# A change to a kernel

A Trainium2 kernel in Tile. Each change is traced through the code before it is run; then its result is given, and at the end why.

## The inputs

From the reference program:

~~~python
D_MODEL = 1024
BATCH = 1
SEQ = 1024
DEPTH = 2
DEC_BATCH = 8
DEC_SEQ = 4
PAST_LEN = 8192
PAGE_SIZE = 128
HEAD_DIM = 64
N_HEADS = D_MODEL // HEAD_DIM
N_GLA = (5 * N_HEADS) // 16
N_RET = (5 * N_HEADS) // 16
N_RWKV = N_HEADS - N_GLA - N_RET
MIX_WIDTH = N_HEADS * HEAD_DIM
RWKV_W = N_RWKV * HEAD_DIM
GLA_DK = HEAD_DIM // 2
GLA_K = N_GLA * GLA_DK
GLA_V = N_GLA * HEAD_DIM
RET_W = N_RET * HEAD_DIM
LORA_W = max(32, int(round(1.8 * D_MODEL ** 0.5 / 32)) * 32)
LORA_A = max(32, int(round(1.8 * D_MODEL ** 0.5 / 32)) * 32)
LORA_G = max(32, int(round(0.6 * D_MODEL ** 0.8 / 32)) * 32)
GLA_LORA = 16
GLA_GATE_NORM = 16.0
CHUNK = 64
D_FF = ((8 * D_MODEL // 3 + 127) // 128) * 128
CONV_W = 3
ALPHA = (2 * DEPTH) ** 0.25
BETA = (8 * DEPTH) ** -0.25
RWKV_GN_EPS = 64e-5
LN_EPS = 1e-5
RMS_EPS = 1e-6
ROPE_BASE = 10000.0
RWKV_SIZES = (RWKV_W, RWKV_W, RWKV_W, LORA_W, LORA_A, LORA_G)
RWKV_COLS = sum(RWKV_SIZES)
GLA_COLS = sum(GLA_SIZES)
~~~

The reference program's inputs, by name, type and shape:

~~~text
x_prompt: float32 [1, 1024, 1024]
x_sample: float32 [8, 4, 1024]
state_rwkv: float32 [2, 8, 6, 64, 64]
state_shift: float32 [2, 8, 1440]
state_gla: float32 [2, 8, 5, 32, 64]
state_ret: float32 [2, 8, 5, 64, 64]
state_conv: float32 [2, 8, 2, 5632]
w_in: float32 [2, 1024, 3696]
rwkv_mu: float32 [2, 1440]
rwkv_w0: float32 [2, 384]
rwkv_bw: float32 [2, 64, 384]
rwkv_a0: float32 [2, 384]
rwkv_ba: float32 [2, 64, 384]
rwkv_bg: float32 [2, 160, 384]
rwkv_kk: float32 [2, 384]
rwkv_ka: float32 [2, 384]
rwkv_rk: float32 [2, 6, 64]
rwkv_lnw: float32 [2, 384]
rwkv_lnb: float32 [2, 384]
gla_bgk: float32 [2, 16, 160]
gla_bgk_b: float32 [2, 160]
gla_norm_w: float32 [2, 64]
w_out: float32 [2, 1024, 1024]
ln1_g: float32 [2, 1024]
ln1_b: float32 [2, 1024]
ln2_g: float32 [2, 1024]
ln2_b: float32 [2, 1024]
ffn_up: float32 [2, 1024, 5632]
ffn_conv_w: float32 [2, 3, 5632]
ffn_conv_b: float32 [2, 5632]
ffn_down: float32 [2, 2816, 1024]
~~~

## The kernel

This version passes the check below. Parts that the changes do not touch are left out, as marked.

~~~python
import math
from contextlib import ExitStack
import numpy as np
import concourse.bass as bass
import concourse.tile as tile
from concourse import mybir
from concourse._compat import with_exitstack
F32 = mybir.dt.float32
F32R = mybir.dt.float32r
I32 = mybir.dt.int32
AF = mybir.ActivationFunctionType
ALU = mybir.AluOpType
PSUM = bass.MemoryType.PSUM
DRAM = bass.MemoryType.DRAM
P = 128
DEPTH = 2
D = 1024
KD = D // P
SEQ = 1024
NSEQ = 8
NSTEP = 4
NS = NSEQ * NSTEP
T = SEQ + NS
PAST = 8192
D_FF = 2816
NJ = D_FF // P
ALPHA = (2 * DEPTH) ** 0.25
NPAIR = 3
NA = 3 + 3 * NPAIR
GW = 320
LAG = 3
WBUFS = 5
EXPM05 = math.exp(-0.5)
NB = ((0, 384), (384, 384), (768, 288))
TT = [(t // 3, (t % 3) * P, P) for t in range(6)] + [(2, NS, P), (2, NS + P, P), (2, 0, NS)]
TS = 8
PP_MU, PP_W0, PP_A0, PP_KK, PP_KA, PP_RK = 0, 12, 15, 18, 21, 24
PP_LN = 27
PP_CV = 59
NPP = PP_CV + 4 * 2 * NJ
PB_LNW, PB_LNB, PB_GNW, PB_BGK = 0, 384, 768, 832
NPB = 992
CS = {}
# ... lines 44 to 50 left out
NCS = _off
@with_exitstack
def step_kernel(ctx: ExitStack, tc: tile.TileContext, xT, wA, wB, wO, wU, wD, pp, pb, lora, bg, bgk, shT, cvT, srw, sgl, srt,
                cst, rot, yT, o_rwp, o_shp, o_glp, o_rtp, o_cvp, o_rws, o_gls, o_rts, depth=DEPTH):
    nc = tc.nc
    V, A, G, TE = nc.vector, nc.scalar, nc.gpsimd, nc.tensor
    def pool(name, bufs=1, space=None, stack=ctx):
        kw = {} if space is None else {"space": space}
        return stack.enter_context(tc.tile_pool(name=name, bufs=bufs, reuse_waits="tile", **kw))
# ... lines 60 to 64 left out
    cs = cp.tile([P, NCS], F32, name="cs")
    nc.sync.dma_start(cs, cst)
    def C(name, rows=P, r0=0):
        o, w = CS[name]
        return cs[r0:r0 + rows, o:o + w]
    ident = C("id")
    def eps(i, rows=P):
        o = CS["eps"][0] + i
        return cs[:rows, o:o + 1]
    def split(dst_h, dst_l, src, le=None):
        A.copy(dst_h, src)
        (le or G).tensor_tensor(dst_l, src, dst_h.bitcast(F32), ALU.subtract)
    def weight(ap, k, c, per, name, pl=None, bufs=WBUFS):
        out = []
        for a in range(0, k, per):
            n = per * c
            raw = wp.tile([P, 640], F32, tag="wr", name=f"{name}r{a}", bufs=2)[:, :n]
            lo = (pl or wp).tile([P, 512 if pl else 640], F32R, tag="wl", name=f"{name}l{a}", bufs=bufs)[:, :n]
            h = (pl or wp).tile([P, 512 if pl else 640], F32R, tag="wh", name=f"{name}h{a}", bufs=bufs)[:, :n]
            nc.sync.dma_start(raw.rearrange("p (a b) -> p a b", a=per), ap[:, a:a + per])
            split(h, lo, raw)
            out += [(h[:, i * c:(i + 1) * c], lo[:, i * c:(i + 1) * c]) for i in range(per)]
        return out
    def rsqrt(pl, x, mul, add):
        r, n = x.shape
        v, y, t = (pl.tile([P, 12], F32, tag=f"nw{i}", name=f"nw{i}", bufs=2)[:r, :n] for i in range(3))
        V.tensor_scalar(v, x, mul, add, ALU.mult, ALU.add)
        V.tensor_scalar(t.bitcast(I32), v.bitcast(I32), 1, None, ALU.logical_shift_right)
        V.tensor_scalar(y.bitcast(I32), t.bitcast(I32), -1.0, float(0x5f3759df), ALU.mult, ALU.add)
        for _ in range(3):
            V.tensor_tensor(t, y, y, ALU.mult)
            V.scalar_tensor_tensor(t, t, -0.5, v, ALU.mult, ALU.mult)
            V.scalar_tensor_tensor(y, t, 1.5, y, ALU.add, ALU.mult)
        return y
    def mm3(ps, lh, ll, rh, rl, first, last):
        TE.matmul(ps, lh, rh, start=first, stop=False)
        TE.matmul(ps, lh, rl, start=False, stop=False)
        TE.matmul(ps, ll, rh, start=False, stop=last)
    def xtiles(what, n):
        w = NB[n][1]
        return (xp.tile([P, KD, w], F32R, tag=f"xh{n}", name=f"{what}h{n}"), xp.tile([P, KD, w], F32R, tag=f"xl{n}", name=f"{what}l{n}"))
    def gemm_ch(w, xs, n, name):
        ps = pg.tile([P, 512], F32, tag="g", name=name)[:, :NB[n][1]]
        xh, xl = xs[n]
        for k in range(KD):
            mm3(ps, w[k][0], w[k][1], xh[:, k], xl[:, k], k == 0, k == KD - 1)
        return ps
    def pmt(name):
        return pm.tile([P, 512], F32, tag="m", name=name)
    rkvd = dp.tile([4, P, NPAIR, T], F32, name="rkvd")
    shd = dp.tile([3, P, T], F32, name="shd")
    tokd = dp.tile([9, P, 7 * GW + 160], F32, name="tokd")
    ydram = dp.tile([9, P, 384], F32, name="ydram")
    xdram = dp.tile([KD, P, T], F32, name="xdram")
    xs = []
    with tc.tile_pool(name="x0", bufs=6, reuse_waits="tile") as x0:
        for n, (o, w) in enumerate(NB):
            hl = xtiles("x", n)
            for k in range(KD):
                raw = x0.tile([P, 384], F32, tag="t", name="x0t")[:, :w]
# ... lines 125 to 127 left out
    for l in range(depth):
        last = l == depth - 1
        lstk = ExitStack()
        lp = lstk.enter_context(tc.tile_pool(name=f"lp{l}", bufs=1, reuse_waits="tile"))
        ppt = lp.tile([P, NPP], F32, tag="ppt", name="ppt")
        nc.scalar.dma_start(ppt, pp[l])
        def pc(i, rows=P, r0=0):
            return ppt[r0:r0 + rows, i:i + 1]
        pbt = lp.tile([P, NPB], F32, name="pbt")
        nc.scalar.dma_start(pbt, pb[l].partition_broadcast(P))
        lneps = lp.tile([P, 1], F32, tag="lneps", name="lneps")
        G.memset(lneps, 1e-5)
        rstk = ExitStack()
        rp = rstk.enter_context(tc.tile_pool(name=f"rp{l}", bufs=1, reuse_waits="tile"))
        pz = rstk.enter_context(tc.tile_pool(name=f"pz{l}", bufs=1, space=PSUM, reuse_waits="tile"))
        pm = rstk.enter_context(tc.tile_pool(name=f"pm{l}", bufs=3, space=PSUM, reuse_waits="tile"))
        lorat = rp.tile([P, 384], F32, name="lorat")
        nc.scalar.dma_start(lorat, lora[l])
        bgt = rp.tile([P, 2, 384], F32, name="bgt")
        nc.scalar.dma_start(bgt[:, 0], bg[l, 0:P])
        nc.scalar.dma_start(bgt[:32, 1], bg[l, P:P + 32])
        bgkt = rp.tile([48, 160], F32, name="bgkt")
        nc.scalar.dma_start(bgkt[32:48], bgk[l])
        sht = rp.tile([P, NA, 8], F32, name="sht")
        nc.scalar.dma_start(sht, shT[l])
        nsh = rp.tile([P, NA, 9], F32, name="nsh")
        plast = rp.tile([P, NA], F32, name="plast")
        dv = rp.tile([P, 24], F32, name="dv")
# ... lines 156 to 159 left out
        rkc = rp.tile([P, NPAIR, 2], F32, name="rkc")
        for j in range(NPAIR):
            V.tensor_scalar(rkc[:, j], C("h2"), pc(PP_RK + j), None, ALU.mult)
        sts = [rp.tile([P, NPAIR, P], F32, tag=f"st{i}", name=f"st{i}") for i in range(2)]
        for t in sts:
            G.memset(t, 0.0)
        def dvc(i, rows=P, r0=0):
            return dv[r0:r0 + rows, i:i + 1]
        def shifted(ps, n, m, dst, rows=P):
            W = NB[n][1]
            t = rp.tile([P, 480], F32, tag="mixt", name="mixt", bufs=1)[:rows, :W]
# ... lines 171 to 188 left out
        def log_gates(n, t):
            tts = (3 * n, 3 * n + 1, 3 * n + 2) if n < 2 else (6, 7, TS)
            zp = pmt("zp")
            z = rp.tile([P, 480], F32, tag="rn", name="z").rearrange("p (i c) -> p i c", i=3)
            e = rp.tile([P, 480], F32, tag="mixt", name="e").rearrange("p (i c) -> p i c", i=3)
# ... lines 194 to 207 left out
        for m in range(NA):
            w = weight(wA[l, m], KD, P, 4, f"wA{m}")
            j, i = divmod(m - 3, 3)
            for n, (o, W) in enumerate(NB):
                ps = gemm_ch(w, xs, n, f"pa{m}_{n}")
                t = rp.tile([P, 384], F32, tag="mx", name="mx", bufs=2)[:, :W]
# ... lines 214 to 228 left out
                if i == 1:
                    sq = rp.tile([P, 480], F32, tag="mixt", name="sq")[:, :W]
# ... lines 231 to 233 left out
                    rn = rp.tile([P, 480], F32, tag="rn", name="rn")[:, :W]
# ... lines 235 to 242 left out
        def load_sh(s, i):
            s.sh[i] = rp.tile([P, NS + 256], F32, tag=f"sh{i}", name=f"sh{i}")[:, :s.W]
            s.load(s.sh[i][:P if i < 2 else 32], shd[i, :P if i < 2 else 32])
        def rwkv_load(b):
# ... lines 247 to 250 left out
            s.cols = (((0, 768, NS),) if b == 0 else ()) + ((s.o0, b * 256 + (NS if b == 3 else 0), 256),)
            def load(dst, src):
                for d, c, w in s.cols:
                    nc.sync.dma_start(dst[..., d:d + w], src[..., c:c + w])
# ... lines 255 to 257 left out
            s.v = rp.tile([P, NPAIR, NS + 256], F32, tag="v", name="v")[:, :, :s.W]
            load(s.v, rkvd[2])
            s.ra = rp.tile([P, NPAIR, 576], F32, tag="ra", name="ra", bufs=2)
            s.pt = rp.tile([P, NPAIR, 300], F32, tag="pt", name="pt", bufs=2)
            s.bn = rp.tile([P, 3, 6], F32, tag="bn", name="bn", bufs=2)
            return s
        def rwkv_prep(s, j):
            W = s.W
            def tmp(name, tag=None, w=NS + 256, bufs=1):
                return rp.tile([P, w], F32, tag=tag or name, name=name, bufs=bufs)[:, :W if w < 300 else w]
# ... lines 268 to 282 left out
            def dn(x, q):
                return x[:, q["d"]].rearrange("p (c t) -> p c t", c=q["g"])
# ... lines 285 to 289 left out
            L = tmp("L")
# ... lines 291 to 320 left out
        def pend(s, j, c):
            return s.pt[:, j, 40 + c * 65 + 64:40 + c * 65 + 65]
        def rwkv_v(s):
            s.gm = rp.tile([P, NPAIR, 1152], F32, tag="gm", name="gm")
            s.bkt = rp.tile([P, NPAIR, 640], F32, tag="bkt", name="bkt")
            s.sav = rp.tile([P, 4, 384], F32, tag="sav", name="sav")
            s.vt = rp.tile([P, 2, 384], F32, tag="vt", name="vt")
# ... lines 328 to 334 left out
            if s.e0:
                s.savs = rp.tile([64, 384], F32, tag="mx", name="savs", bufs=2)
                s.vts = rp.tile([P, 480], F32, tag="rn", name="vts")[:NS, 0:384].unsqueeze(1)
# ... lines 338 to 369 left out
        def rwkv_solve(s):
            ns = 48 + (6 if s.e0 else 0)
            gd = dp.tile([54, 32, 32], F32, tag="gd", name="gd", bufs=2)[:ns]
            ud = dp.tile([54, 32, 32], F32, tag="ud", name="ud", bufs=2)[:ns]
            def pieces(x):
                for j in range(NPAIR):
                    g3 = s.gm[:, j, P:].rearrange("p (c t) -> p c t", t=P)
                    for d in range(2):
                        q0 = (2 * j + d) * 8
                        yield g3[d * 32:(d + 1) * 32, :, 64 + d * 32:96 + d * 32], x[q0:q0 + 8].rearrange("q s t -> s q t")
                    if s.e0:
                        yield (s.gm[0:NS, j, 0:P].rearrange("p (h i t) -> p h i t", h=2, i=2)[:, :, 1],
                               x[48 + 2 * j:50 + 2 * j].rearrange("q s t -> s q t"))
            for g, x in pieces(gd):
                nc.sync.dma_start(x, g)
            S = rp.tile([54, 32, 32], F32, tag="S", name="S")[:ns]
            nc.sync.dma_start(S, gd)
            for i in range(1, 31):
                tm = rp.tile([54, 256], F32, tag="tm", name="tm")[:ns, :i * (31 - i)].rearrange("p (a b) -> p a b", a=i)
# ... lines 389 to 397 left out
            x11 = rp.tile([P, NPAIR, NS + 256], F32, tag="v", name="x11")
# ... lines 399 to 414 left out
        def rwkv_core(Cn, gmc, savc, state, update):
            C2, w = 2 * Cn, len(gmc) * P
            zy = pz.tile([P, 512], F32, tag="zy", name="zy")
# ... lines 418 to 421 left out
            zs = rp.tile([64, 384], F32, tag="zs", name="zs")[:Cn, :w]
            A.copy(zs, zy[Cn:C2, :w])
            sp = pz.tile([P, 512], F32, tag="su", name="sp")
# ... lines 425 to 431 left out
        def prompt_chunk(s, c, st, new, ysd):
# ... lines 433 to 435 left out
            def state(zy):
                for j in range(NPAIR):
                    TE.matmul(zy[:, j * P:(j + 1) * P], s.ra[:, j, 64 + c * P:64 + (c + 1) * P], st[:, j], start=j == 0, stop=False)
            def update():
                up = pz.tile([P, 512], F32, tag="su", name="up")
                for j in range(NPAIR):
                    for h in range(2):
                        hs = slice(h * 64, h * 64 + 64)
                        TE.matmul(up[hs, j * 64:(j + 1) * 64], s.bkt[:, j, P + c * P + h * 64:P + c * P + h * 64 + 64],
                                  savc[:, j * P + h * 64:j * P + h * 64 + 64], start=True, stop=True)
                for h in range(2):
                    hs = slice(h * 64, h * 64 + 64)
                    V.tensor_tensor(new[hs, :, hs], new[hs, :, hs], up[hs, 0:192].rearrange("p (j v) -> p j v", j=NPAIR), ALU.add)
            gmc = [s.gm[:, j, P + c * 256:P + (c + 1) * 256].rearrange("p (h t) -> p h t", h=2) for j in range(NPAIR)]
            A.copy(ysd, rwkv_core(64, gmc, savc, state, update))
        def sample_chunk(s, j, ysd):
            ss = rp.tile([P, 576], F32, tag="bk", name="ss", bufs=3)[:, :512].rearrange("p (b v) -> p b v", b=8)
            nc.scalar.dma_start(ss, srw[l, j])
            savc = s.savs[:, j * P:(j + 1) * P]
            def state(out):
                am = rp.tile([P, 2, 8, 2, NS], F32, tag="S", name="am")
                for h in range(2):
                    for i in range(2):
                        V.scalar_tensor_tensor(am[:, h, :, i], s.ra[:, j, i * NS:(i + 1) * NS].unsqueeze(1).to_broadcast([P, 8, NS]),
                                               C("h2")[:, h:h + 1], C("seq").rearrange("p (b t) -> p b t", b=8), ALU.mult, ALU.mult)
                for h in range(2):
                    for b in range(8):
                        TE.matmul(out[:64, h * 64:(h + 1) * 64], am[:, h, b].rearrange("p i t -> p (i t)"), ss[:, b],
                                  start=h == 0 and b == 0, stop=False)
            gmc = s.gm[:64, j, 0:P].rearrange("p (h t) -> p h t", h=2)
            A.copy(ysd, rwkv_core(NS, [gmc], savc, state, lambda: None))
            up = pz.tile([P, 512], F32, tag="su", name="ups")
            for h in range(2):
                hs = slice(h * 64, h * 64 + 64)
                sx = rp.tile([64, 8, 64], F32, tag="S", name="sx")
# ... lines 471 to 477 left out
        def rwkv_out(s, y, bv, bn, c0, rows, dst):
            ni = y.shape[1]
            mv = rp.tile([P, 2, 6, 2], F32, tag="gmv", name="gmv", bufs=2)[:rows, :ni]
            def hv(x):
                return x.rearrange("p i (h v) -> p (i h) v", v=64)
            def bc(x):
                return x.unsqueeze(2).to_broadcast([rows, 6 * ni, 64])
            def row(o):
                return pbt[:rows, o:o + 384].unsqueeze(1).to_broadcast([rows, ni, 384])
            for i in range(ni):
                for h in range(6):
                    st = rp.tile([P, 6], F32, tag="gst", name="gst", bufs=2)[:rows]
# ... lines 490 to 506 left out
        def rwkv_front(b):
            s = rwkv_load(b)
            s.bk = [rwkv_prep(s, j) for j in range(NPAIR)]
            return s
        def rwkv_mid(s):
            rwkv_v(s)
            for j in range(NPAIR):
                rwkv_g(s, j, s.bk[j])
            rwkv_solve(s)
# ... lines 516 to 518 left out
        for b in range(4):
            load_sh(s, 1)
            load_sh(s, 2)
            if s.e0:
                yss = rp.tile([P, 480], F32, tag="mixt", name="yss")[:NS, 0:384].unsqueeze(1)
# ... lines 524 to 526 left out
            ys = rp.tile([P, 2, 384], F32, tag="ys", name="ys")
# ... lines 528 to 535 left out
        for j in range(NPAIR):
            for h in range(2):
                hs = slice(h * 64, h * 64 + 64)
                nc.sync.dma_start(o_rwp[l, j, hs], sts[cur][hs, j, hs])
        for gi in range(7):
            w = weight(wB[l, gi], KD, GW, 2, f"wB{gi}")
            for tt, (n, o, rows) in enumerate(TT):
                ps = pg.tile([P, 512], F32, tag="g", name="gt")
                xh, xl = xs[n]
                for k in range(KD):
                    mm3(ps[:, 0:GW], xh[:, k, o:o + P], xl[:, k, o:o + P], w[k][0], w[k][1], k == 0, k == KD - 1)
                t = rp.tile([P, GW], F32, tag="ev", name="ev", bufs=2)[:rows]
                ps = ps[:rows, 0:GW]
                if gi in (2, 6):
                    A.activation(t, ps, AF.Tanh, scale=0.5)
                    V.scalar_tensor_tensor(t, t, 1.0, ps, ALU.add, ALU.mult)
                else:
                    A.copy(t, ps)
                nc.sync.dma_start(tokd[tt, :rows, gi * GW:(gi + 1) * GW], t)
        rstk.close()
        gstk = ExitStack()
        gp_ = gstk.enter_context(tc.tile_pool(name=f"gp{l}", bufs=1, reuse_waits="tile"))
        pm = gstk.enter_context(tc.tile_pool(name=f"pn{l}", bufs=5, space=PSUM, reuse_waits="tile"))
        class LayerNorm:
            def __init__(self, n, acc, pl, ps):
                W = NB[n][1]
                self.n, self.pl, self.acc, self.ps = n, pl, acc, ps
                self.s1 = pl.tile([P, 384], F32, tag="s1", name="s1", bufs=2)[:, :W]
                self.s2 = pl.tile([P, 384], F32, tag="s2", name="s2", bufs=2)[:, :W]
            def add(self, k):
                acc = self.acc
                if k == 0:
                    A.activation(self.s2, acc[0], AF.Square)
                    return
                sq = self.pl.tile([P, 384], F32, tag="sq", name="sq", bufs=1)[:, :NB[self.n][1]]
                A.activation(sq, acc[k], AF.Square)
                V.tensor_tensor(self.s1, acc[0] if k == 1 else self.s1, acc[k], ALU.add)
                G.tensor_tensor(self.s2, self.s2, sq, ALU.add)
            def finish(self, gcol, out_split, name):
                s1, s2 = self.s1, self.s2
                W = NB[self.n][1]
                mp1 = self.ps("lnm")[:, :W]
                mp2 = self.ps("lnv")[:, :W]
                TE.matmul(mp1, C("ones"), s1, start=True, stop=True)
                TE.matmul(mp2, C("ones"), s2, start=True, stop=True)
                A.copy(s1, mp1)
                A.activation(s2, mp1, AF.Square)
                V.tensor_tensor(s2, mp2, s2, ALU.subtract)
                A.activation(s2, s2, AF.Ln, bias=lneps)
                A.activation(s2, s2, AF.Exp, scale=-0.5)
                hl = xtiles(name, self.n) if out_split else None
                for k, a in enumerate(self.acc):
                    V.tensor_tensor(a, a, s1, ALU.subtract)
                    V.tensor_tensor(a, a, s2, ALU.mult)
                    A.activation(a, a, AF.Identity, scale=pc(gcol + k), bias=pc(gcol + 8 + k))
                    if out_split:
                        split(hl[0][:, k], hl[1][:, k], a)
                return hl
        def hv(x):
            return x.rearrange("p (h v) -> p h v", v=64)
        def finish(op, rows, dst, gate, nw):
            sq = gp_.tile([P, GW], F32, tag="rsq", name="rsq", bufs=1)[:rows]
            A.activation(sq, op, AF.Square)
            sm = gp_.tile([P, 5], F32, tag="rsm", name="rsm", bufs=2)[:rows]
            V.tensor_reduce(sm, hv(sq), mybir.AxisListType.X, ALU.add)
            sm = rsqrt(gp_, sm, 1.0 / 64, 1e-6)
            if nw:
                G.tensor_tensor(hv(gate), hv(gate), pbt[:rows, PB_GNW:PB_GNW + 64].unsqueeze(1).to_broadcast([rows, 5, 64]), ALU.mult)
            V.tensor_tensor(hv(dst), hv(op), sm.unsqueeze(2).to_broadcast([rows, 5, 64]), ALU.mult)
            V.scalar_tensor_tensor(dst, dst, 0.5, gate, ALU.mult, ALU.mult)
        sg = gp_.tile([P, 2, 64], F32, tag="sg", name="sg")
        G.memset(sg, 0.0)
        sr = gp_.tile([P, 3, 64], F32, tag="sr", name="sr")
        G.memset(sr, 0.0)
        seq = C("seq").rearrange("p (b t) -> p b t", b=8)
        def spread(v, h):
            vx = gp_.tile([NS, 8, 64], F32, tag="vx", name="vx", bufs=1)
            V.tensor_tensor(vx, v[:, h * 64:(h + 1) * 64].unsqueeze(1).to_broadcast([NS, 8, 64]),
                            C("row8", NS).unsqueeze(2).to_broadcast([NS, 8, 64]), ALU.mult)
            return vx.rearrange("p b v -> p (b v)")
        def gla(tt, dst):
            n, o, rows = TT[tt]
            smp = tt == TS
            tk = gp_.tile([P, 3, GW], F32, tag="tg", name="tg", bufs=2)[:rows]
            nc.sync.dma_start(tk, tokd[tt, :rows, 0:3 * GW].rearrange("p (i c) -> p i c", i=3))
            v, gt = tk[:, 0], tk[:, 2]
            lg = gp_.tile([P, 160], F32, tag="lg", name="lg", bufs=2)[:rows]
            nc.sync.dma_start(lg, tokd[tt, :rows, 7 * GW:])
            bp = pmt("bp")
            TE.matmul(bp[:rows, 0:160], C("tri_s" if smp else "tri", rows), lg, start=True, stop=True)
            nb = 8 if smp else 2
            ind = C("ind8" if smp else "ind2", rows)
            TE.matmul(bp[:, 256:256 + nb], lg[:, 0:P], ind, start=True, stop=True)
            TE.matmul(bp[:32, 288:288 + nb], lg[:, P:160], ind, start=True, stop=True)
            eb = gp_.tile([P, 2, 8], F32, tag="eb", name="eb", bufs=2)[:, :, :nb]
            A.activation(eb[:, 0], bp[:, 256:256 + nb], AF.Exp)
            A.activation(eb[:32, 1], bp[:32, 288:288 + nb], AF.Exp)
            E = gp_.tile([P, GW], F32, tag="E", name="E", bufs=1)[:rows]
            A.activation(E[:, 0:P], bp[:rows, 0:P], AF.Exp, bias=eps(2, rows))
            A.activation(E[:, P:2 * P], bp[:rows, 0:P], AF.Exp, scale=-1.0)
            A.activation(E[:, 256:288], bp[:rows, P:160], AF.Exp, bias=eps(2, rows))
            A.activation(E[:, 288:320], bp[:rows, P:160], AF.Exp, scale=-1.0)
            qk = tk[:, 1]
            V.tensor_tensor(qk, qk, E, ALU.mult)
            tp = pmt("gtp")
            TE.transpose(tp[:, 0:rows], qk[:, 0:P], ident[:rows, :rows])
            TE.transpose(tp[:, P:P + rows], qk[:, P:2 * P], ident[:rows, :rows])
            TE.matmul(tp[:64, 2 * P:2 * P + rows], qk[:, 256:320], ident[:rows, :rows], start=True, stop=True)
            qT = gp_.tile([P, 8, P], F32, tag="qT", name="qT", bufs=3)[:, :, :rows]
            A.copy(qT[:, 0], tp[:, P:P + rows])
            V.tensor_tensor(qT[:, 1:5], tp[:, 0:rows].unsqueeze(1).to_broadcast([P, 4, rows]),
                            C("m4").unsqueeze(2).to_broadcast([P, 4, rows]), ALU.mult)
            A.copy(qT[:32, 5], tp[0:32, 256:256 + rows])
            A.copy(qT[:32, 6], tp[32:64, 256:256 + rows])
            def hq(h):
                return (slice(0, P), 1 + h, 0) if h < 4 else (slice(0, 32), 5, 1)
            def hk(h):
                return qk[:, P + h * 32:P + h * 32 + 32] if h < 4 else qk[:, 288:320]
            at = gp_.tile([P, 5, P], F32, tag="at", name="at", bufs=3)[:rows, :, :rows]
            mk = C("smask" if smp else "glamask", rows)
            for g0, g1 in ((0, 4), (4, 5)):
                sp = pmt("gsp")
                if g0 == 0:
                    TE.matmul(sp[:rows, 0:4 * rows].rearrange("p (h t) -> p h t", h=4), qT[:, 0], qT[:, 1:5], start=True, stop=True)
                else:
                    TE.matmul(sp[:rows, 0:rows], qT[:32, 6], qT[:32, 5], start=True, stop=True)
                V.tensor_tensor(at[:, g0:g1], sp[:rows, 0:(g1 - g0) * rows].rearrange("p (h t) -> p h t", t=rows),
                                mk.unsqueeze(1).to_broadcast([rows, g1 - g0, rows]), ALU.mult)
            yield
            op = pmt("gop")
            for h in range(5):
                TE.matmul(op[:rows, h * 64:(h + 1) * 64], at[:, h], v[:, h * 64:(h + 1) * 64], start=h == 0, stop=False)
            if smp:
                sm_ = gp_.tile([P, 3, 8, 64], F32, tag="sgs", name="sgs")
                nc.scalar.dma_start(sm_[:, 0], sgl[l, 0:P])
                nc.scalar.dma_start(sm_[:32, 1], sgl[l, P:160])
                for h in range(5):
                    hs, iq, g = hq(h)
                    pr_ = P if h < 4 else 32
                    qm = gp_.tile([P, 8, NS], F32, tag="qm", name="qm", bufs=1)
                    V.tensor_tensor(qm[:pr_], qT[:pr_, iq].unsqueeze(1).to_broadcast([pr_, 8, NS]), seq[:pr_], ALU.mult)
                    for b in range(8):
                        TE.matmul(op[:NS, h * 64:(h + 1) * 64], qm[hs, b], sm_[hs, g, b], start=False, stop=h == 4 and b == 7)
                for i, (g0, g1, pr_) in enumerate(((0, 4, P), (4, 5, 32))):
                    up = pmt("gup")
                    for h in range(g0, g1):
                        TE.matmul(up[(h - g0) * 32:(h - g0) * 32 + 32, :], hk(h), spread(v, h), start=True, stop=True)
                    u3 = up[:pr_].rearrange("p (b v) -> p b v", b=8)
                    V.tensor_tensor(sm_[:pr_, i], sm_[:pr_, i], u3, ALU.add)
                    V.tensor_tensor(sm_[:pr_, i], sm_[:pr_, i], eb[:pr_, i].unsqueeze(2).to_broadcast([pr_, 8, 64]), ALU.mult)
                nc.sync.dma_start(o_gls[l, 0:P], sm_[:, 0])
                nc.sync.dma_start(o_gls[l, P:160], sm_[:32, 1])
            else:
                for ch in range(2):
                    cr = slice(ch * 64, ch * 64 + 64)
                    for h in range(5):
                        hs, iq, g = hq(h)
                        TE.matmul(op[cr, h * 64:(h + 1) * 64], qT[hs, iq, cr], sg[hs, g], start=False, stop=h == 4)
                    up = pmt("gup")
                    for h in range(5):
                        r0 = h * 32 if h < 4 else 0
                        c0 = 0 if h < 4 else 64
                        TE.matmul(up[r0:r0 + 32, c0:c0 + 64], hk(h)[cr], v[cr, h * 64:(h + 1) * 64], start=True, stop=True)
                    for i, pr_ in ((0, P), (1, 32)):
                        V.tensor_tensor(sg[:pr_, i], sg[:pr_, i], up[:pr_, i * 64:(i + 1) * 64], ALU.add)
                        V.tensor_scalar(sg[:pr_, i], sg[:pr_, i], eb[:pr_, i, ch:ch + 1], None, ALU.mult)
            finish(op[:rows, 0:GW], rows, dst, gt, True)
        def ret(tt, dst):
            n, o, rows = TT[tt]
            smp = tt == TS
            tk = gp_.tile([P, 4, GW], F32, tag="tr", name="tr", bufs=2)[:rows]
            nc.sync.dma_start(tk, tokd[tt, :rows, 3 * GW:7 * GW].rearrange("p (i c) -> p i c", i=4))
            v, gt = tk[:, 0], tk[:, 3]
            rt = gp_.tile([P, 2, GW], F32, tag="rt", name="rt", bufs=1)[:rows]
            nc.sync.dma_start(rt, rot[tt, :rows])
            x = tk[:, 1:3].rearrange("p a c -> p (a c)").rearrange("p (h i d) -> p h i d", i=2, d=32)
            qk = gp_.tile([P, 2 * GW], F32, tag="qk", name="qk", bufs=2)[:rows]
            qv = qk.rearrange("p (h i d) -> p h i d", i=2, d=32)
            cv_ = rt[:, 0].rearrange("p (h d) -> p h d", d=32)
            sv_ = rt[:, 1].rearrange("p (h d) -> p h d", d=32)
            V.tensor_tensor(qv[:, :, 0], x[:, :, 0], cv_, ALU.mult)
            V.tensor_tensor(qv[:, :, 1], x[:, :, 1], cv_, ALU.mult)
            V.tensor_tensor(x[:, :, 0], x[:, :, 0], sv_, ALU.mult)
            G.tensor_tensor(x[:, :, 1], x[:, :, 1], sv_, ALU.mult)
            V.tensor_tensor(qv[:, :, 0], qv[:, :, 0], x[:, :, 1], ALU.subtract)
            G.tensor_tensor(qv[:, :, 1], qv[:, :, 1], x[:, :, 0], ALU.add)
            qT = gp_.tile([P, 8, P], F32, tag="qT", name="rqT", bufs=3)[:, :, :rows]
            tp = pmt("rtp")
            tp2 = pmt("rtp")
            for g in range(4):
                TE.transpose(tp[:, g * rows:(g + 1) * rows], qk[:, g * P:(g + 1) * P], ident[:rows, :rows])
            TE.transpose(tp2[:, :rows], qk[:, 512:640], ident[:rows, :rows])
            A.copy(qT[:, 0:2], tp[:, 2 * rows:4 * rows].rearrange("p (g t) -> p g t", g=2))
            for h in range(2):
                A.activation(qT[:, 2 + h:6:2], tp[:, 0:2 * rows].rearrange("p (g t) -> p g t", g=2), AF.Copy, scale=C("h2")[:, h:h + 1])
            A.copy(qT[:64, 6], tp2[0:64, :rows])
            A.copy(qT[:64, 7], tp2[64:128, :rows])
            def hx(h):
                return (slice(0, 64), 6, slice(0, 64), 2) if h == 4 else (slice(0, P), 2 + h, slice((h % 2) * 64, (h % 2) * 64 + 64), h // 2)
            def hk(h):
                return qk[:, 576:640] if h == 4 else qk[:, 256 + h * 64:320 + h * 64]
            at = gp_.tile([P, 5, P], F32, tag="at", name="at", bufs=3)[:rows, :, :rows]
            mk = C("smask" if smp else "retmask", rows)
            sp = pmt("rsp")
            sp2 = pmt("rsp")
            for g in range(2):
                TE.matmul(sp[:rows, 2 * g * rows:2 * (g + 1) * rows].rearrange("p (h t) -> p h t", h=2), qT[:, g], qT[:, 2 + 2 * g:4 + 2 * g],
                          start=True, stop=True)
            TE.matmul(sp2[:rows, 0:rows], qT[:64, 7], qT[:64, 6], start=True, stop=True)
            V.tensor_tensor(at[:, 0:4], sp[:rows, 0:4 * rows].rearrange("p (h t) -> p h t", t=rows),
                            mk.unsqueeze(1).to_broadcast([rows, 4, rows]), ALU.mult)
            V.tensor_tensor(at[:, 4], sp2[:rows, 0:rows], mk, ALU.mult)
            yield
            op = pmt("rop")
            for h in range(5):
                TE.matmul(op[:rows, h * 64:(h + 1) * 64], at[:, h], v[:, h * 64:(h + 1) * 64], start=h == 0, stop=False)
            if smp:
                sm_ = gp_.tile([P, 3, 8, 64], F32, tag="sgs", name="srs")
# ... lines 754 to 756 left out
                for h in range(5):
                    hs, iq, _, g = hx(h)
                    g_ = P if g < 2 else 64
                    qm = gp_.tile([P, 8, NS], F32, tag="qm", name="rqm", bufs=1)
                    V.tensor_tensor(qm[:g_], qT[:g_, iq].unsqueeze(1).to_broadcast([g_, 8, NS]), seq[:g_], ALU.mult)
                    for b in range(8):
                        TE.matmul(op[:NS, h * 64:(h + 1) * 64], qm[hs, b], sm_[hs, g, b], start=False, stop=h == 4 and b == 7)
                for g in range(3):
                    g_ = P if g < 2 else 64
                    up = pmt("rup")
                    for h in range(2 * g, min(2 * g + 2, 5)):
                        TE.matmul(up[hx(h)[2], :], hk(h), spread(v, h), start=True, stop=True)
                    o4 = CS["gend4"][0] + g
                    V.tensor_tensor(sm_[:g_, g], sm_[:g_, g], up[:g_].rearrange("p (b v) -> p b v", b=8), ALU.add)
                    V.tensor_scalar(sm_[:g_, g], sm_[:g_, g], cs[:g_, o4:o4 + 1], None, ALU.mult)
                    nc.sync.dma_start(o_rts[l, g * P:g * P + g_], sm_[:g_, g])
            else:
                for h in range(5):
                    hs, iq, _, g = hx(h)
                    TE.matmul(op[:, h * 64:(h + 1) * 64], qT[hs, iq], sr[hs, g], start=False, stop=h == 4)
                up = pmt("rup")
                for h in range(5):
                    _, _, hs, g = hx(h)
                    TE.matmul(up[hs, g * 64:(g + 1) * 64], hk(h), v[:, h * 64:(h + 1) * 64], start=True, stop=True)
                u3 = up[:, 0:192].rearrange("p (g v) -> p g v", g=3)
                V.tensor_tensor(sr[:, 0:2], sr[:, 0:2], u3[:, 0:2], ALU.add)
                V.tensor_tensor(sr[:64, 2], sr[:64, 2], u3[:64, 2], ALU.add)
            finish(op[:rows, 0:GW], rows, dst, gt, False)
        xsrc = xT if l == 0 else xdram
        x1 = [None] * 3
        def yrows(tt, yt, ys_):
            _, to, rows = TT[tt]
            for g in range(2):
                tp = pmt("ytp")[:, 0:4 * rows].rearrange("p (k t) -> p k t", k=4)
                for k in range(4):
                    TE.transpose(tp[:, k], yt[:, (4 * g + k) * P:(4 * g + k + 1) * P], ident[:rows, :rows])
                h_, l_ = (ys_[i][:, 4 * g:4 * g + 4, to:to + rows] for i in range(2))
                A.copy(h_, tp)
                V.tensor_tensor(l_, tp, h_.bitcast(F32), ALU.subtract)
        def out_proj(n, ysx):
            o, W = NB[n]
            acc = [gp_.tile([P, 384], F32, tag="ac", name="ac", bufs=8)[:, :W] for _ in range(KD)]
            ln = LayerNorm(n, acc, gp_, pmt)
            for m in range(KD):
                w = weight(wO[l, m], KD, P, 4, f"wO{m}")
                xr = gp_.tile([P, 384], F32, tag="xr", name="xr", bufs=2)[:, :W]
                nc.scalar.dma_start(xr, xsrc[m, :, o:o + W])
                ps = gemm_ch(w, ysx, n, f"po{m}")
                V.scalar_tensor_tensor(acc[m], xr, ALPHA, ps, ALU.mult, ALU.add)
                ln.add(m)
            x1[n] = ln.finish(PP_LN, True, "x1")
        todo = []
        def run(keep):
            while len(todo) > keep:
                f = todo.pop(0)
                if hasattr(f, "__next__"):
                    for _ in f:
                        pass
                else:
                    f()
        for n in range(3):
            ysx = [None] * 3
            ysx[n] = xtiles("y", n)
            for tt in (range(3 * n, 3 * n + 3) if n < 2 else (TS, 6, 7)):
                _, to, rows = TT[tt]
                yt = gp_.tile([P, D], F32, tag="yt", name="yt", bufs=2)[:rows]
                nc.sync.dma_start(yt[:, 0:384], ydram[tt, :rows])
                for f in (gla(tt, yt[:, 384:704]), ret(tt, yt[:, 704:1024])):
                    next(f)
                    todo.append(f)
                    run(LAG)
                todo.append(lambda tt=tt, yt=yt, y=ysx[n]: yrows(tt, yt, y))
            todo.append(lambda n=n, ysx=ysx: out_proj(n, ysx))
        run(0)
        nc.sync.dma_start(o_glp[l, 0:P], sg[:, 0])
        nc.sync.dma_start(o_glp[l, P:160], sg[:32, 1])
        for g in range(3):
            g_ = P if g < 2 else 64
            og = CS["gend"][0] + g
            V.tensor_scalar(sr[:g_, g], sr[:g_, g], cs[:g_, og:og + 1], None, ALU.mult)
            nc.sync.dma_start(o_rtp[l, g * P:g * P + g_], sr[:g_, g])
        gstk.close()
        fstk = ExitStack()
        fp = fstk.enter_context(tc.tile_pool(name=f"fp{l}", bufs=1, reuse_waits="tile"))
        pd = fstk.enter_context(tc.tile_pool(name=f"pd{l}", bufs=5, space=PSUM, reuse_waits="tile"))
        acc = [[fp.tile([P, w], F32, tag=f"acc{n}", name=f"acc{n}", bufs=8) for _ in range(KD)] for n, (o, w) in enumerate(NB)]
        cvt = fp.tile([P, 2 * NJ, 16], F32, tag="cvt", name="cvt")
        nc.scalar.dma_start(cvt, cvT[l])
        ncv = fp.tile([P, 2 * NJ, 18], F32, tag="ncv", name="ncv")
        def up_conv(t, i, n, w, prev):
            W = NB[n][1]
            ps = gemm_ch(w, x1, n, f"pu{t}")
            u = fp.tile([P, 386], F32, tag="u", name="u", bufs=3)
            if n == 0:
                G.memset(u[:, 0:2], 0.0)
            elif n == 1:
                G.tensor_copy(u[:, 0:2], prev[:, 384:386])
            if n < 2:
                A.copy(u[:, 2:386], ps)
                rg = [(u[:, 0:386], 384, 0, False)]
            else:
                s = u[:, 0:48].rearrange("p (b t) -> p b t", b=8)
                G.tensor_copy(s[:, :, 0:2], cvt[:, t].rearrange("p (b t) -> p b t", b=8))
                G.tensor_copy(u[:, 48:50], prev[:, 384:386])
                A.copy(s[:, :, 2:6], ps[:, 0:NS].rearrange("p (b t) -> p b t", b=8))
                A.copy(u[:, 50:306], ps[:, NS:288])
                rg = [(s, 4, 0, True), (u[:, 48:306], 256, NS, False)]
                G.tensor_copy(ncv[:, t, 0:2], u[:, 304:306])
                G.tensor_copy(ncv[:, t, 2:18].rearrange("p (b t) -> p b t", b=8), s[:, :, 4:6])
            c = fp.tile([P, 384], F32, tag=f"c{i}", name="c", bufs=4 if i == 0 else 2)
# ... lines 867 to 877 left out
        GRP = 2
        lns = [None] * 3
        xs = [None] * 3
        for g0 in range(0, NJ, GRP):
            hs_, wd_ = [], []
            for j in range(g0, min(g0 + GRP, NJ)):
# ... lines 884 to 891 left out
                for n in range(3):
                    c, prev = up_conv(j + NJ, 1, n, w, prev)
                    V.tensor_tensor(c, ca[n], c, ALU.mult)
                    hh = fp.tile([P, NB[n][1]], F32R, tag=f"hh{n}", name="hh", bufs=2)
                    hl_ = fp.tile([P, NB[n][1]], F32R, tag=f"hl{n}", name="hl", bufs=2)
# ... lines 897 to 900 left out
            def down(m, n):
                ps = pd.tile([P, 512], F32, tag="d", name="pd")[:, :NB[n][1]]
                for i in range(len(hs_)):
                    mm3(ps, wd_[i][m][0], wd_[i][m][1], hs_[i][n][0], hs_[i][n][1], i == 0, i == len(hs_) - 1)
                if g0 == 0:
                    V.scalar_tensor_tensor(acc[n][m], x1[n][0][:, m].bitcast(F32), ALPHA, ps, ALU.mult, ALU.add)
                    V.scalar_tensor_tensor(acc[n][m], x1[n][1][:, m].bitcast(F32), ALPHA, acc[n][m], ALU.mult, ALU.add)
                else:
                    V.tensor_tensor(acc[n][m], acc[n][m], ps, ALU.add)
# ... lines 910 to 915 left out
            for n, (o, W) in enumerate(NB):
                ln = LayerNorm(n, acc[n], fp, lambda name: pd.tile([P, 512], F32, tag="d", name=name))
# ... lines 918 to 925 left out
_A_COLS = []
# ... lines 927 to 936 left out
_A_COLS = np.array(_A_COLS)
_GL, _RT = 1440, 2416
_r = lambda a, b: list(range(a, b))
_B_COLS = np.array(_r(_GL + 320, _GL + 640)
# ... lines 941 to 945 left out
_TOK = np.concatenate([np.arange(768), 1024 + np.arange(NS), np.arange(768, 1024)])
def _pad_cols(a, cols):
    out = np.zeros(a.shape[:-1] + (len(cols),), a.dtype)
    ok = cols >= 0
    out[..., ok] = a[..., cols[ok]]
    return out
def _consts():
    c = np.zeros((P, NCS), np.float64)
    def put(name, a):
        o, w = CS[name]
        a = np.asarray(a, np.float64).reshape(a.shape[0], -1)
        assert a.shape[1] == w, (name, a.shape)
        c[:a.shape[0], o:o + w] = a
# ... lines 959 to 963 left out
    put("rkmask", np.tile(np.concatenate([s <= t, s < t], 1), (2, 1)) * 1.0)
    s, t = np.arange(NS)[:, None], np.arange(NS)[None]
    blk = s // 4 == t // 4
    put("rkmask_s", np.tile(np.concatenate([blk & (s <= t), blk & (s < t)], 1), (2, 1)) * 1.0)
    sq = (np.arange(8)[:, None] == np.arange(NS)[None] // 4) * 1.0
    put("seq", np.tile(sq.reshape(1, -1), (P, 1)))
    put("row8", np.tile(sq.T, (4, 1)))
# ... lines 971 to 980 left out
    put("scan", np.tile(np.concatenate([np.arange(NS) % 4 != 0, np.arange(256) % 64 != 0]) * 1.0, (P, 1)))
    put("eps", np.tile(np.array([[64e-5, 1e-6, math.log(32 ** -0.5), 1.0, 8 * math.log(2.0)]]), (P, 1)))
# ... lines 983 to 994 left out
        rows = TT[tt][2]
# ... lines 996 to 1007 left out
def host_inputs(inp):
    f = {k: np.asarray(v) for k, v in inp.items()}
    L = DEPTH
    x = np.concatenate([f["x_prompt"].reshape(SEQ, D), f["x_sample"].reshape(NS, D)])[_TOK]
    d = {"xT": x.T.reshape(KD, P, T)}
    def tiles(w, m):
        return w.reshape(L, KD, P, m, -1).transpose(0, 3, 2, 1, 4)
# ... lines 1015 to 1037 left out
OUTS = {"yT": (KD, P, T), "o_rwp": (DEPTH, 3, P, 64), "o_shp": (DEPTH, P, NA, 9), "o_glp": (DEPTH, 160, 64), "o_rtp": (DEPTH, 320, 64),
        "o_cvp": (DEPTH, P, 2 * NJ, 18), "o_rws": (DEPTH, 3, P, 8, 64), "o_gls": (DEPTH, 160, 8, 64), "o_rts": (DEPTH, 320, 8, 64)}
def host_outputs(o):
    L = DEPTH
# ... lines 1042 to 1051 left out
    rtp = o["o_rtp"].reshape(L, 1, 5, 64, 64)
# ... lines 1053 to 1055 left out
def kernel(**inputs):
# ... lines 1057 to 1060 left out
    for name, a in host_inputs(inputs).items():
        arrays[f"in_{name}_dram"] = a
        args[name] = nc.dram_tensor(f"in_{name}_dram", a.shape, mybir.dt.from_np(a.dtype), kind="ExternalInput").ap()
    for name, shape in OUTS.items():
        args[name] = nc.dram_tensor(f"out_{name}_dram", shape, F32, kind="ExternalOutput").ap()
# ... lines 1066 to 1070 left out
~~~

## The check

Each version is built for the chip and then run in the instruction-level simulator with its race detector on. The run must end, and the outputs must be finite and agree with the reference within bounds. A version can fail by a data race, a semaphore race, a deadlock, NaN or inf, wrong values, a read of memory that it has not written, or a refusal by the build. The simulator fills memory that was never written with NaN and refuses most reads of bytes that still belong to an earlier tile. Tile gives a tile its slot at its first write; tiles of one tag take their slots in the order in which the code first writes them, while other ready work may be reordered; a deadlock over slots is found when the kernel is built.

## Change 1, to the kernel above

~~~diff
--- before.py
+++ after.py
@@ -555,7 +555,11 @@
         rstk.close()
         gstk = ExitStack()
         gp_ = gstk.enter_context(tc.tile_pool(name=f"gp{l}", bufs=1, reuse_waits="tile"))
-        pm = gstk.enter_context(tc.tile_pool(name=f"pn{l}", bufs=5, space=PSUM, reuse_waits="tile"))
+        pn = gstk.enter_context(tc.tile_pool(name=f"pn{l}", bufs=1, space=PSUM, reuse_waits="tile"))
+        def front(name):
+            return pn.tile([P, 512], F32, tag="f", name=name, bufs=3)
+        def back(name):
+            return pn.tile([P, 512], F32, tag="b", name=name, bufs=2)
         class LayerNorm:
             def __init__(self, n, acc, pl, ps):
                 W = NB[n][1]
@@ -594,14 +598,15 @@
         def hv(x):
             return x.rearrange("p (h v) -> p h v", v=64)
         def finish(op, rows, dst, gate, nw):
-            sq = gp_.tile([P, GW], F32, tag="rsq", name="rsq", bufs=1)[:rows]
-            A.activation(sq, op, AF.Square)
+            A.copy(dst, op)
+            sq = gp_.tile([P, GW], F32, tag="rsq", name="rsq", bufs=2)[:rows]
+            A.activation(sq, dst, AF.Square)
             sm = gp_.tile([P, 5], F32, tag="rsm", name="rsm", bufs=2)[:rows]
             V.tensor_reduce(sm, hv(sq), mybir.AxisListType.X, ALU.add)
             sm = rsqrt(gp_, sm, 1.0 / 64, 1e-6)
             if nw:
                 G.tensor_tensor(hv(gate), hv(gate), pbt[:rows, PB_GNW:PB_GNW + 64].unsqueeze(1).to_broadcast([rows, 5, 64]), ALU.mult)
-            V.tensor_tensor(hv(dst), hv(op), sm.unsqueeze(2).to_broadcast([rows, 5, 64]), ALU.mult)
+            V.tensor_tensor(hv(dst), hv(dst), sm.unsqueeze(2).to_broadcast([rows, 5, 64]), ALU.mult)
             V.scalar_tensor_tensor(dst, dst, 0.5, gate, ALU.mult, ALU.mult)
         sg = gp_.tile([P, 2, 64], F32, tag="sg", name="sg")
         G.memset(sg, 0.0)
@@ -621,7 +626,7 @@
             v, gt = tk[:, 0], tk[:, 2]
             lg = gp_.tile([P, 160], F32, tag="lg", name="lg", bufs=2)[:rows]
             nc.sync.dma_start(lg, tokd[tt, :rows, 7 * GW:])
-            bp = pmt("bp")
+            bp = front("bp")
             TE.matmul(bp[:rows, 0:160], C("tri_s" if smp else "tri", rows), lg, start=True, stop=True)
             nb = 8 if smp else 2
             ind = C("ind8" if smp else "ind2", rows)
@@ -637,7 +642,7 @@
             A.activation(E[:, 288:320], bp[:rows, P:160], AF.Exp, scale=-1.0)
             qk = tk[:, 1]
             V.tensor_tensor(qk, qk, E, ALU.mult)
-            tp = pmt("gtp")
+            tp = front("gtp")
             TE.transpose(tp[:, 0:rows], qk[:, 0:P], ident[:rows, :rows])
             TE.transpose(tp[:, P:P + rows], qk[:, P:2 * P], ident[:rows, :rows])
             TE.matmul(tp[:64, 2 * P:2 * P + rows], qk[:, 256:320], ident[:rows, :rows], start=True, stop=True)
@@ -653,16 +658,22 @@
                 return qk[:, P + h * 32:P + h * 32 + 32] if h < 4 else qk[:, 288:320]
             at = gp_.tile([P, 5, P], F32, tag="at", name="at", bufs=3)[:rows, :, :rows]
             mk = C("smask" if smp else "glamask", rows)
-            for g0, g1 in ((0, 4), (4, 5)):
-                sp = pmt("gsp")
-                if g0 == 0:
-                    TE.matmul(sp[:rows, 0:4 * rows].rearrange("p (h t) -> p h t", h=4), qT[:, 0], qT[:, 1:5], start=True, stop=True)
-                else:
-                    TE.matmul(sp[:rows, 0:rows], qT[:32, 6], qT[:32, 5], start=True, stop=True)
-                V.tensor_tensor(at[:, g0:g1], sp[:rows, 0:(g1 - g0) * rows].rearrange("p (h t) -> p h t", t=rows),
-                                mk.unsqueeze(1).to_broadcast([rows, g1 - g0, rows]), ALU.mult)
+            sp = front("gsp")
+            TE.matmul(sp[:rows, 0:4 * rows].rearrange("p (h t) -> p h t", h=4), qT[:, 0], qT[:, 1:5], start=True, stop=True)
+            TE.matmul(tp[:rows, 384:384 + rows], qT[:32, 6], qT[:32, 5], start=True, stop=True)
+            V.tensor_tensor(at[:, 0:4], sp[:rows, 0:4 * rows].rearrange("p (h t) -> p h t", t=rows),
+                            mk.unsqueeze(1).to_broadcast([rows, 4, rows]), ALU.mult)
+            V.tensor_tensor(at[:, 4], tp[:rows, 384:384 + rows], mk, ALU.mult)
             yield
-            op = pmt("gop")
+            if not smp:
+                up = back("gup")
+                for ch in range(2):
+                    cr = slice(ch * 64, ch * 64 + 64)
+                    for h in range(5):
+                        r0 = h * 32 if h < 4 else 0
+                        c0 = ch * 128 + (0 if h < 4 else 64)
+                        TE.matmul(up[r0:r0 + 32, c0:c0 + 64], hk(h)[cr], v[cr, h * 64:(h + 1) * 64], start=True, stop=True)
+            op = back("gop")
             for h in range(5):
                 TE.matmul(op[:rows, h * 64:(h + 1) * 64], at[:, h], v[:, h * 64:(h + 1) * 64], start=h == 0, stop=False)
             if smp:
@@ -677,7 +688,7 @@
                     for b in range(8):
                         TE.matmul(op[:NS, h * 64:(h + 1) * 64], qm[hs, b], sm_[hs, g, b], start=False, stop=h == 4 and b == 7)
                 for i, (g0, g1, pr_) in enumerate(((0, 4, P), (4, 5, 32))):
-                    up = pmt("gup")
+                    up = back("gup")
                     for h in range(g0, g1):
                         TE.matmul(up[(h - g0) * 32:(h - g0) * 32 + 32, :], hk(h), spread(v, h), start=True, stop=True)
                     u3 = up[:pr_].rearrange("p (b v) -> p b v", b=8)
@@ -691,13 +702,8 @@
                     for h in range(5):
                         hs, iq, g = hq(h)
                         TE.matmul(op[cr, h * 64:(h + 1) * 64], qT[hs, iq, cr], sg[hs, g], start=False, stop=h == 4)
-                    up = pmt("gup")
-                    for h in range(5):
-                        r0 = h * 32 if h < 4 else 0
-                        c0 = 0 if h < 4 else 64
-                        TE.matmul(up[r0:r0 + 32, c0:c0 + 64], hk(h)[cr], v[cr, h * 64:(h + 1) * 64], start=True, stop=True)
                     for i, pr_ in ((0, P), (1, 32)):
-                        V.tensor_tensor(sg[:pr_, i], sg[:pr_, i], up[:pr_, i * 64:(i + 1) * 64], ALU.add)
+                        V.tensor_tensor(sg[:pr_, i], sg[:pr_, i], up[:pr_, ch * 128 + i * 64:ch * 128 + (i + 1) * 64], ALU.add)
                         V.tensor_scalar(sg[:pr_, i], sg[:pr_, i], eb[:pr_, i, ch:ch + 1], None, ALU.mult)
             finish(op[:rows, 0:GW], rows, dst, gt, True)
         def ret(tt, dst):
@@ -706,7 +712,7 @@
             tk = gp_.tile([P, 4, GW], F32, tag="tr", name="tr", bufs=2)[:rows]
             nc.sync.dma_start(tk, tokd[tt, :rows, 3 * GW:7 * GW].rearrange("p (i c) -> p i c", i=4))
             v, gt = tk[:, 0], tk[:, 3]
-            rt = gp_.tile([P, 2, GW], F32, tag="rt", name="rt", bufs=1)[:rows]
+            rt = gp_.tile([P, 2, GW], F32, tag="rt", name="rt", bufs=2)[:rows]
             nc.sync.dma_start(rt, rot[tt, :rows])
             x = tk[:, 1:3].rearrange("p a c -> p (a c)").rearrange("p (h i d) -> p h i d", i=2, d=32)
             qk = gp_.tile([P, 2 * GW], F32, tag="qk", name="qk", bufs=2)[:rows]
@@ -720,8 +726,8 @@
             V.tensor_tensor(qv[:, :, 0], qv[:, :, 0], x[:, :, 1], ALU.subtract)
             G.tensor_tensor(qv[:, :, 1], qv[:, :, 1], x[:, :, 0], ALU.add)
             qT = gp_.tile([P, 8, P], F32, tag="qT", name="rqT", bufs=3)[:, :, :rows]
-            tp = pmt("rtp")
-            tp2 = pmt("rtp")
+            tp = front("rtp")
+            tp2 = front("rtp")
             for g in range(4):
                 TE.transpose(tp[:, g * rows:(g + 1) * rows], qk[:, g * P:(g + 1) * P], ident[:rows, :rows])
             TE.transpose(tp2[:, :rows], qk[:, 512:640], ident[:rows, :rows])
@@ -736,17 +742,20 @@
                 return qk[:, 576:640] if h == 4 else qk[:, 256 + h * 64:320 + h * 64]
             at = gp_.tile([P, 5, P], F32, tag="at", name="at", bufs=3)[:rows, :, :rows]
             mk = C("smask" if smp else "retmask", rows)
-            sp = pmt("rsp")
-            sp2 = pmt("rsp")
+            sp = front("rsp")
             for g in range(2):
                 TE.matmul(sp[:rows, 2 * g * rows:2 * (g + 1) * rows].rearrange("p (h t) -> p h t", h=2), qT[:, g], qT[:, 2 + 2 * g:4 + 2 * g],
                           start=True, stop=True)
-            TE.matmul(sp2[:rows, 0:rows], qT[:64, 7], qT[:64, 6], start=True, stop=True)
+            TE.matmul(tp2[:rows, 256:256 + rows], qT[:64, 7], qT[:64, 6], start=True, stop=True)
             V.tensor_tensor(at[:, 0:4], sp[:rows, 0:4 * rows].rearrange("p (h t) -> p h t", t=rows),
                             mk.unsqueeze(1).to_broadcast([rows, 4, rows]), ALU.mult)
-            V.tensor_tensor(at[:, 4], sp2[:rows, 0:rows], mk, ALU.mult)
+            V.tensor_tensor(at[:, 4], tp2[:rows, 256:256 + rows], mk, ALU.mult)
             yield
-            op = pmt("rop")
+            op = back("rop")
+            if not smp:
+                for h in range(5):
+                    _, _, hs, g = hx(h)
+                    TE.matmul(op[hs, GW + g * 64:GW + (g + 1) * 64], hk(h), v[:, h * 64:(h + 1) * 64], start=True, stop=True)
             for h in range(5):
                 TE.matmul(op[:rows, h * 64:(h + 1) * 64], at[:, h], v[:, h * 64:(h + 1) * 64], start=h == 0, stop=False)
             if smp:
@@ -763,7 +772,7 @@
                         TE.matmul(op[:NS, h * 64:(h + 1) * 64], qm[hs, b], sm_[hs, g, b], start=False, stop=h == 4 and b == 7)
                 for g in range(3):
                     g_ = P if g < 2 else 64
-                    up = pmt("rup")
+                    up = back("rup")
                     for h in range(2 * g, min(2 * g + 2, 5)):
                         TE.matmul(up[hx(h)[2], :], hk(h), spread(v, h), start=True, stop=True)
                     o4 = CS["gend4"][0] + g
@@ -774,11 +783,7 @@
                 for h in range(5):
                     hs, iq, _, g = hx(h)
                     TE.matmul(op[:, h * 64:(h + 1) * 64], qT[hs, iq], sr[hs, g], start=False, stop=h == 4)
-                up = pmt("rup")
-                for h in range(5):
-                    _, _, hs, g = hx(h)
-                    TE.matmul(up[hs, g * 64:(g + 1) * 64], hk(h), v[:, h * 64:(h + 1) * 64], start=True, stop=True)
-                u3 = up[:, 0:192].rearrange("p (g v) -> p g v", g=3)
+                u3 = op[:, GW:512].rearrange("p (g v) -> p g v", g=3)
                 V.tensor_tensor(sr[:, 0:2], sr[:, 0:2], u3[:, 0:2], ALU.add)
                 V.tensor_tensor(sr[:64, 2], sr[:64, 2], u3[:64, 2], ALU.add)
             finish(op[:rows, 0:GW], rows, dst, gt, False)
@@ -787,7 +792,7 @@
         def yrows(tt, yt, ys_):
             _, to, rows = TT[tt]
             for g in range(2):
-                tp = pmt("ytp")[:, 0:4 * rows].rearrange("p (k t) -> p k t", k=4)
+                tp = front("ytp")[:, 0:4 * rows].rearrange("p (k t) -> p k t", k=4)
                 for k in range(4):
                     TE.transpose(tp[:, k], yt[:, (4 * g + k) * P:(4 * g + k + 1) * P], ident[:rows, :rows])
                 h_, l_ = (ys_[i][:, 4 * g:4 * g + 4, to:to + rows] for i in range(2))
@@ -796,7 +801,7 @@
         def out_proj(n, ysx):
             o, W = NB[n]
             acc = [gp_.tile([P, 384], F32, tag="ac", name="ac", bufs=8)[:, :W] for _ in range(KD)]
-            ln = LayerNorm(n, acc, gp_, pmt)
+            ln = LayerNorm(n, acc, gp_, front)
             for m in range(KD):
                 w = weight(wO[l, m], KD, P, 4, f"wO{m}")
                 xr = gp_.tile([P, 384], F32, tag="xr", name="xr", bufs=2)[:, :W]
@@ -826,7 +831,10 @@
                     todo.append(f)
                     run(LAG)
                 todo.append(lambda tt=tt, yt=yt, y=ysx[n]: yrows(tt, yt, y))
-            todo.append(lambda n=n, ysx=ysx: out_proj(n, ysx))
+            if n:
+                todo.append(lambda n=n - 1, y=prev: out_proj(n, y))
+            prev = ysx
+        todo.append(lambda: out_proj(2, prev))
         run(0)
         nc.sync.dma_start(o_glp[l, 0:P], sg[:, 0])
         nc.sync.dma_start(o_glp[l, P:160], sg[:32, 1])
~~~

### Trace

1. The diff, hunk by hunk.
 - PSUM pool `pn{l}`: five slots of one tag become tag "f" with 3 slots (`front`) and tag "b" with 2 (`back`); `pm` is no longer rebound here.
 - `finish`: `A.copy(dst, op)` comes first and later reads use `dst`; "rsq" goes to 2 slots.
 - `gla` front: bp, gtp and gsp use tag f; the score of head 4 goes to `tp[:rows, 384:384 + rows]`.
 - `gla` back: one `up` for both chunks (columns `ch * 128 + ...`), filled before `op`; both use tag b. Sample `up` uses tag b.
 - `ret`: "rt" goes to 2 slots; rtp, rtp and rsp use tag f; the score of head 4 goes to `tp2[:rows, 256:256 + rows]`.
 - `ret` back: the state update goes into `op[hs, GW + g * 64:...]` ahead of the output group; sample `up` uses tag b.
 - `yrows` and `LayerNorm` use `front`; `out_proj(n - 1)` is queued after group n, and `out_proj(2, prev)` last.

2. Names. Does anything in this phase still call `pmt`, whose `pm` now names a closed pool? The printed calls in `gla`, `ret`, `yrows` and `out_proj` are all replaced, and the FFN's `LayerNorm` uses `pd`. Lines 754 to 756 in `ret` are not printed. The next layer rebinds `pm` before using it. Banks: 3 + 2 equals the old 5, so the PSUM total is unchanged.

3. Queue, LAG = 3. Tile 0 leaves g0, r0, y0. Tile 1: after g1 joins, g0 is popped; after r1, r0; the list is then y0, g1, r1, y1. Tile 2: g2 joins, then y0 and g1 are popped; r2 joins, then r1 is popped. Fronts alive when g2 is built are g1, r1, g2, which fits the 3 slots of "at" and "qT". At tile 8: the list is y4, g5, r5, y5, op0; g8 joins, and y4, g5 and r5 are popped. At tile 6: the list is op0, g8, r8, y8; g6 joins with fronts g8, r8, g6 alive, then op0 and g8 are popped. At the end y7, op1 and op2 run in turn. `lambda: out_proj(2, prev)` reads `prev` late, but `run(0)` runs before the FFN rebinds it. `y=prev` is bound early, and `ysx[n-1]` is the filled entry. The y and x1 tiles of one n keep their order within tag xh{n}.

4. Slots of f. `gla` holds bp, tp and sp: three at most. bp is released by the Exp reads, and tp by the read into `at[:, 4]`. `ret` holds tp, tp2 and sp. `yrows` holds one at a time, `out_proj` two (lnm, lnv). No front tile needs a later back tile. Slots of b: a prompt `gla` holds up and op, both slots. op is released by `A.copy(dst, op)`, up by the second chunk's V add, and neither waits for a third b tile. Sample: op plus one up at a time; each up is read by V before the next one needs a slot. No cycle appears.

5. Head 4's score in `tp`. Columns 384 to 511 lie inside the 512-column bank, and earlier contents occupy 0 to 383. `start=True` clears written-bits over the bank, not data, and nothing accumulates in tp. The matmul needs `qT[:32, 6]`, copied from tp, so the transposes are complete by then. For tp2, columns 256 to 383 follow the same pattern through `A.copy(qT[:64, 7], tp2[64:128, :rows])`. Both are sound.

6. `ret` op. Does the update's `start=True` harm the output group? All five update matmuls are issued before `at[:, h]` with `start=h == 0`; that one clears bits and keeps columns 320 to 511. Later matmuls write only columns 0 to 319. Is partition range 64:128 of g = 2 read unwritten? `u3[:64, 2]` excludes it. Contraction here is over all 128 rows of `hk(h)` and `v`, so the row position does not change among the updates.

7. `finish`. `dst` is a yt slice written by A.copy before Square and the V multiply read it; the in-place V operation has matching shapes. Extra SBUF is 1280 + 2560 bytes per partition; the total cannot be formed from the printed lines.

8. `gla` up, run by hand. The line is `TE.matmul(up[r0:r0 + 32, c0:c0 + 64], hk(h)[cr], v[cr, h * 64:(h + 1) * 64], start=True, stop=True)`. ch = 0: cr = 0:64, so both operands start at partition 0; outputs are quadrants 0 to 3 at columns 0:64, and head 4 goes to quadrant 0 at 64:128. ch = 1: cr = 64:128, so operands start at partition 64; outputs are quadrants 0 to 3 at columns 128:192, and head 4 to quadrant 0 at 192:256.
 Values: the columns are disjoint, each matmul is its own group, and the V add reads `ch * 128 + i * 64`, which matches. Cleared bits do no harm.

9. Can two of those writes be in the array together? The Trainium skill's TensorE page takes the row tile from the operands' start partition, and says matmuls on different row groups run concurrently, starting about 4 ns apart. Chunk 0 with K = 64 sits on the lower row tile and chunk 1 with K = 64 on the upper. The tenth-to-last pair in question is ch 0, h 4 (rows 0:64, quadrant 0) and directly behind it ch 1, h 0 (rows 64:128, quadrant 0), both into the one bank of `up`.
 Correction to the wording: these are the fifth and sixth of the ten matmuls, adjacent in the queue.
 The skill's PSUM page says writes from different row tiles must not reach one bank at the same time, that the hardware does not arbitrate, and that on one bank and quadrant they raise a collision or give silently wrong sums.

10. Does anything put a completion wait between them? hk(h) and v were ready before either chunk, and no A, V or G instruction stands between the chunks. Two TensorE writes into one tile receive only queue order, not a semaphore wait, and queue order does not keep two row tiles apart. Before the change each chunk had its own `up = pmt("gup")`: two tiles live together never share a bank, and a slot used again waits for its release. Merging the two removed that separation.

11. Do other merged writes share the fault? `op[cr, ...]` contracts from partition 0 in both chunks (128 rows, or 32 for head 4). Sample `up` contracts over 32 rows from partition 0. The `ret` updates use 128 rows. Only the merged `up` in the prompt `gla` mixes row tiles 0 and 64, and it occurs in every prompt tile.

12. Weighing. Slots, queue, columns, written-bits and names all hold where printed. The fault that stands is the unordered pair of TensorE writes from two row tiles into the bank of `up`. It occurs on every schedule that keeps the written order, from the first prompt tile on. The forecast is a PSUM bank conflict reported as a race; the remaining doubt is whether the detector models overlap of row tiles.

Verdict before the run: it fails with a data race (chance of passing: 30 in 100).

### Result

The version failed with a data race.

~~~text
PsumBankConflict: PSUM bank conflict (core 0): PE WRITE(gup_6497) and the earlier PE WRITE(gup_6497) both use PSUM bank 6, partitions 0-31, and nothing orders them: the earlier instruction is PE instruction #3446 and engine PE is only synchronized with PE instructions through #3438. PSUM collision: two Tensor Engine matmuls from different row tiles (stationary operands at SBUF partitions 0 and 64, tiling mode 64x32) write the same PSUM bank quadrant (partitions 0-31 and 0-31) without ordering. The PE array runs different row tiles of one tiling mode concurrently; on trn2 this is NRT error 1004 (PSUM_COLLISION) at 4 or more fp32 columns per matmul and silently wrong sums at 1-2 columns.
Prior Instruction I-6502 :  PE Matmult out=[dt.float32@gup_6497_set+64:[[512, 32], [1, 64]]] in=[dt.float32@tg_6400_set+256:[[960, 64], [1, 64]], dt.float32@tg_6400_set+608:[[960, 64], [1, 32]]] start_tensor_calc=True stop_tensor_calc=True tile_size=(64, 32) tile_position=(0, 0) 
Current Instruction I-6503 :  PE Matmult out=[dt.float32@gup_6497_set+128:[[512, 32], [1, 64]]] in=[dt.float32@tg_6400_set+61440:[[960, 64], [1, 64]], dt.float32@tg_6400_set+61888:[[960, 64], [1, 32]]] start_tensor_calc=True stop_tensor_calc=True tile_size=(64, 32) tile_position=(64, 0) 
~~~

## Trying a fix

Steps 8 to 11 found this fault. The message's `gup_6497` is the prompt `up`: I-6502, at column 64 and `tile_position=(0, 0)`, is chunk 0's head 4; I-6503, at column 128 and `(64, 0)`, is chunk 1's head 0. A repair must complete one before the other.

~~~diff
--- before.py
+++ after.py
@@ -666,12 +666,13 @@
             V.tensor_tensor(at[:, 4], tp[:rows, 384:384 + rows], mk, ALU.mult)
             yield
+            def update(dst_up, ch):
+                cr = slice(ch * 64, ch * 64 + 64)
+                for h in range(5):
+                    r0 = h * 32 if h < 4 else 0
+                    c0 = 0 if h < 4 else 64
+                    TE.matmul(dst_up[r0:r0 + 32, c0:c0 + 64], hk(h)[cr], v[cr, h * 64:(h + 1) * 64], start=True, stop=True)
             if not smp:
                 up = back("gup")
-                for ch in range(2):
-                    cr = slice(ch * 64, ch * 64 + 64)
-                    for h in range(5):
-                        r0 = h * 32 if h < 4 else 0
-                        c0 = ch * 128 + (0 if h < 4 else 64)
-                        TE.matmul(up[r0:r0 + 32, c0:c0 + 64], hk(h)[cr], v[cr, h * 64:(h + 1) * 64], start=True, stop=True)
+                update(up, 0)
             op = back("gop")
             for h in range(5):
@@ -704,6 +705,8 @@
                         TE.matmul(op[cr, h * 64:(h + 1) * 64], qT[hs, iq, cr], sg[hs, g], start=False, stop=h == 4)
                     for i, pr_ in ((0, P), (1, 32)):
-                        V.tensor_tensor(sg[:pr_, i], sg[:pr_, i], up[:pr_, ch * 128 + i * 64:ch * 128 + (i + 1) * 64], ALU.add)
+                        V.tensor_tensor(sg[:pr_, i], sg[:pr_, i], up[:pr_, i * 64:(i + 1) * 64], ALU.add)
                         V.tensor_scalar(sg[:pr_, i], sg[:pr_, i], eb[:pr_, i, ch:ch + 1], None, ALU.mult)
+                    if ch == 0:
+                        update(up, 1)
             finish(op[:rows, 0:GW], rows, dst, gt, True)
         def ret(tt, dst):
~~~

Chunk 1's matmuls now overwrite columns that chunk 0's V adds read. They wait for those adds, which waited for chunk 0's matmuls, so the two row tiles are ordered. Both updates stay ahead of their own chunk's output, and tag b still holds two tiles. V waits only for earlier matmuls, so no cycle forms. The remaining risk is a later fault that the first one hid, in `ret` or in the slots. Chance of passing: 85 in 100.

The patched version passed the check.

The run confirms in the simulator alone, with no run on a chip, that the patch cures the fault: the wait now stands in the program. Chunk 1's update gives up its place ahead of chunk 0's V adds. "Both updates stay ahead of their own chunk's output" is false in part: the `at[:, h]` matmuls, which write both chunks' rows, precede `update(up, 1)`. V also waits for `eb`, which A writes. "A repair must complete one before the other" is too strict: a second PSUM tile for chunk 1, live beside the first, would put its writes in another bank.

## Why change 1 failed

The deciding rule is on the Trainium skill's PSUM page: software must order writes from different row tiles of one tiling mode into one bank and quadrant; disjoint columns do not help. Before the change one thing kept the chunks' updates apart. Each chunk had its own `pmt("gup")`. The change took it away.

The fault is not only the simulator's: each matmul writes 64 columns, above the 4 at which that page gives error 1004.

The trace in hindsight. The forecast before the first run was right. Steps 8 to 10 decided it, and they hold. The result settles the doubt in step 12: the detector does model row tiles.

The patched version keeps tags f and b, the late `out_proj`, the scores in `tp` and `tp2`, and the larger "rsq" and "rt". Its pass agrees with steps 2 to 7, which found no failure in these parts. Step 2 rested partly on unprinted lines of `ret`, and step 7 left the SBUF total open; the run ended without a refusal over either. No second fault showed.

To carry over. When a change merges matmul outputs into one PSUM tile, list each matmul's operand start partition: writes from different row tiles of one tiling mode (here 0 and 64) into one bank quadrant need ordering or separate PSUM tiles, even with disjoint columns.
